# A change to a kernel

A Trainium2 kernel in Tile. Each change is traced through the code before it is run; then its result is given, and at the end why.

## The inputs

From the reference program:

~~~python
D_MODEL = 1024
BATCH = 1
SEQ = 512
DEPTH = 1
DEC_BATCH = 1
DEC_SEQ = 2048
PAST_LEN = 128
D_MIX = D_MODEL
D_A = D_MIX // 2
N_HEADS_A = 4
HEAD_A = D_A // N_HEADS_A
CHUNK_A = 128
D_B = D_MIX - D_A
N_HEADS_B = 4
HEAD_V_B = D_B // N_HEADS_B
D_K_B = D_B // 2
HEAD_K_B = D_K_B // N_HEADS_B
GATE_RANK = 16
GATE_NORMALIZER = 16.0
CHUNK_B = 64
EPS = 1e-6
SPLITS = [D_A, D_A, D_A, D_K_B, D_K_B, D_B, D_B, GATE_RANK, GATE_RANK]
D_IN = sum(SPLITS)
kernel_name = "hybrid_gmlp_gla_bidir_encoder"
_first_inputs = setup_inputs
_narrow_inputs = setup_inputs
_drawn_inputs = setup_inputs
def setup_inputs(seed: int = 0) -> dict:
    key = jax.random.key(seed)
    ks = jax.random.split(key, 16)
    f32 = jnp.float32
    nrm = lambda k, shape, scale: jax.random.normal(k, shape, f32) * scale
    return {
        "x_prompt": nrm(ks[0], (BATCH, SEQ, D_MODEL), 1.0),
        "x_sample": nrm(ks[1], (DEC_BATCH, DEC_SEQ, D_MODEL), 1.0),
        "norm_pre": 1.0 + nrm(ks[2], (DEPTH, D_MODEL), 0.02),
        "w_in": nrm(ks[3], (DEPTH, D_MODEL, D_IN), D_MODEL ** -0.5),
        "w_sp": nrm(ks[4], (DEPTH, N_HEADS_A, CHUNK_A, CHUNK_A), 0.5 * CHUNK_A ** -0.5),
        "b_sp": 1.0 + nrm(ks[5], (DEPTH, N_HEADS_A, CHUNK_A), 0.02),
        "g_v_a": 1.0 + nrm(ks[6], (DEPTH, D_A), 0.02),
        "w_gk_fwd": nrm(ks[7], (DEPTH, GATE_RANK, D_K_B), GATE_RANK ** -0.5),
        "b_gk_fwd": nrm(ks[8], (DEPTH, D_K_B), 0.01),
        "w_gk_bwd": nrm(ks[9], (DEPTH, GATE_RANK, D_K_B), GATE_RANK ** -0.5),
        "b_gk_bwd": nrm(ks[10], (DEPTH, D_K_B), 0.01),
        "g_norm_b": 1.0 + nrm(ks[11], (DEPTH, HEAD_V_B), 0.02),
        "w_out": nrm(ks[12], (DEPTH, D_MIX, D_MODEL), D_MIX ** -0.5),
        "norm_post": 1.0 + nrm(ks[13], (DEPTH, D_MODEL), 0.02),
    }
def setup_inputs(seed=0):
    import zlib
    import numpy as np
    out = dict(_first_inputs(seed))
    spreads = {}
    factors = {'b_sp': 33.92,
     'g_v_a': 63.549,
     'b_gk_fwd': 29.659,
     'b_gk_bwd': 27.66,
     'g_norm_b': 19.428,
     'norm_post': 11.011}
    for name, (base, spread) in spreads.items():
        noise = np.random.default_rng([zlib.crc32(name.encode()), seed]).standard_normal(out[name].shape)
        drawn = base * np.exp(spread * noise) if base else spread * noise
        out[name] = __import__('jax').numpy.asarray(drawn.astype(out[name].dtype))
    for name, factor in factors.items():
        out[name] = (out[name] * factor).astype(out[name].dtype)
    return out
def setup_inputs(seed=0):
    out = dict(_narrow_inputs(seed))
    wider = {'b_sp': 5.27, 'g_v_a': 5.45, 'g_norm_b': 5.3, 'norm_post': 3.1}
    for name, times in wider.items():
        mean = out[name].mean()
        out[name] = (mean + times * (out[name] - mean)).astype(out[name].dtype)
    return out
def setup_inputs(seed=0):
    import zlib
    import numpy as np
    out = dict(_drawn_inputs(seed))
    spreads = {}
    factors = {}
    for name, (base, spread) in spreads.items():
        noise = np.random.default_rng([zlib.crc32(name.encode()), seed]).standard_normal(out[name].shape)
        drawn = base * np.exp(spread * noise) if base else spread * noise
        out[name] = __import__('jax').numpy.asarray(drawn.astype(out[name].dtype))
    for name, factor in factors.items():
        out[name] = (out[name] * factor).astype(out[name].dtype)
    return out
~~~

## The kernel

This version passes the check below.

~~~python
from contextlib import ExitStack
import concourse.bass as bass
import concourse.tile as tile
from concourse import bass_isa, mybir
from concourse._compat import with_exitstack
from concourse.masks import make_identity
F32 = mybir.dt.float32
F32R = mybir.dt.float32r
F16 = mybir.dt.float16
I32 = mybir.dt.int32
AF = mybir.ActivationFunctionType
ALU = mybir.AluOpType
AX = mybir.AxisListType
P = 128
D = 1024
KC = 8
BT = 512
NB = 5
H = 4
DK = 64
EPS = 1e-6
GN = 16.0
COL_U, COL_V, COL_Z, COL_Q, COL_VB, COL_ZB, COL_LR = 0, 512, 1024, 1536, 2048, 2560, 3072
XS = 1024.0
WS = 16384.0
VS = 512.0
@with_exitstack
def tile_hybrid_gmlp_gla(ctx: ExitStack, tc: tile.TileContext, x_prompt, x_sample, norm_pre, w_in,
                         w_sp, b_sp, g_v_a, w_gk_fwd, b_gk_fwd, w_gk_bwd, b_gk_bwd, g_norm_b,
                         w_out, norm_post, y_prompt, y_sample):
    nc = tc.nc
    PSUM = bass.MemoryType.PSUM
    cp = ctx.enter_context(tc.tile_pool(name="const", bufs=1))
    wp = ctx.enter_context(tc.tile_pool(name="wpool", bufs=6))
    hp = ctx.enter_context(tc.tile_pool(name="hpool", bufs=2))
    bp = ctx.enter_context(tc.tile_pool(name="big", bufs=3))
    xp = ctx.enter_context(tc.tile_pool(name="xpool", bufs=2))
    tp = ctx.enter_context(tc.tile_pool(name="temps", bufs=1))
    sp = ctx.enter_context(tc.tile_pool(name="small", bufs=3))
    dp = ctx.enter_context(tc.tile_pool(name="scratch", bufs=1, space=bass.MemoryType.DRAM))
    pj = ctx.enter_context(tc.tile_pool(name="ps_proj", bufs=2, space=PSUM))
    pt = ctx.enter_context(tc.tile_pool(name="ps_tr", bufs=2, space=PSUM))
    psx = ctx.enter_context(tc.tile_pool(name="ps_sc", bufs=1, space=PSUM))
    po = ctx.enter_context(tc.tile_pool(name="ps_out", bufs=2, space=PSUM))
    def xrows(t, n):
        if t < 512:
            return x_prompt[0, t:t + n, :]
        return x_sample[0, t - 512:t - 512 + n, :]
    def yrows(t, n):
        if t < 512:
            return y_prompt[0, t:t + n, :]
        return y_sample[0, t - 512:t - 512 + n, :]
    scr = [dp.tile([P, 4, 5, BT], F32, name=f"scr{b}", tag=f"scr{b}") for b in range(NB)]
    ident = cp.tile([P, P], F32, name="ident")
    make_identity(nc, ident)
    neghalf = cp.tile([P, 4], F32, name="neghalf")
    nc.vector.memset(neghalf, -0.5)
    npre = cp.tile([P, KC], F32, name="npre")
    nc.sync.dma_start(out=npre, in_=norm_pre[0].rearrange("(k p) -> p k", p=P))
    anp = cp.tile([P, KC], F32, name="anp")
    nc.scalar.activation(anp, npre, AF.Abs)
    ones1 = cp.tile([1, P], F32, name="ones1")
    nc.vector.memset(ones1, 1.0)
    early, mains, aux, late = [], [], [], []
    def step(tasks, rev=False):
        for g in list(reversed(tasks) if rev else tasks):
            if next(g, "end") == "end":
                tasks.remove(g)
    def slot(main=None, new=(), first=(), rev=False, bg=0):
        early.extend(first)
        aux.extend(new)
        step(mains)
        step(early)
        step(aux, rev)
        work(bg)
        if main is not None:
            mains.append(main)
            next(main)
        for f in late:
            f()
        late.clear()
    hT = [None] * NB
    def x_stats(xt, junk, name):
        ms = sp.tile([P, 1], F32, name=f"xms{name}", tag="xms")
        nc.scalar.activation(junk, xt, AF.Square, accum_out=ms)
        nc.vector.tensor_scalar(ms, ms, 1.0 / (D * XS * XS), EPS / (XS * XS), op0=ALU.mult, op1=ALU.add)
        nc.gpsimd.tensor_tensor(ms, ms, neghalf[:, 0:1], op=ALU.pow)
        return ms
    def g_xprep(b, i):
        xt = xp.tile([P, D], F32, name=f"x{b}_{i}", tag="x")
        nc.sync.dma_start(out=xt, in_=xrows(b * BT + i * P, P))
        yield
        xs = xp.tile([P, 2, D], F16, name=f"xs{b}_{i}", tag="x")
        ms = x_stats(xt, xs[:, 0, :], f"{b}_{i}")
        yield
        nc.scalar.activation(xs[:, 0, :], xt, AF.Copy, scale=ms)
        nc.vector.scalar_tensor_tensor(xs[:, 1, :], xt, ms, xs[:, 0, :], op0=ALU.mult, op1=ALU.subtract)
        yield
        if i == 0:
            hT[b] = hp.tile([P, KC, 2, BT], F16, name=f"hT{b}", tag="hT")
        for a in range(2):
            nc.sync.dma_start_transpose(out=hT[b][:, :, a, i * P:(i + 1) * P], in_=xs[:, a, :])
    def x0_transpose(i, xt):
        trs = []
        for j in range(2):
            tr = pt.tile([P, 4, P], F32, name=f"xtr{i}_{j}", tag="tr")
            for k in range(4):
                nc.tensor.transpose(tr[:, k, :], xt[:, (4 * j + k) * P:(4 * j + k + 1) * P], ident)
            trs.append(tr)
        return trs
    def x0_hi(i, trs):
        for j in range(2):
            nc.scalar.activation(hT[0][:, 4 * j:4 * j + 4, 0, i * P:(i + 1) * P], trs[j], AF.Copy)
    def x0_lo(i, trs, j):
        nc.vector.tensor_tensor(hT[0][:, 4 * j:4 * j + 4, 1, i * P:(i + 1) * P], trs[j],
                                hT[0][:, 4 * j:4 * j + 4, 0, i * P:(i + 1) * P], op=ALU.subtract)
    def pow2_below(m2, name):
        nc.vector.tensor_scalar(m2, m2, 1e-30, None, op0=ALU.max)
        e = sp.tile([m2.shape[0], 1], F32, name=f"e_{name}", tag=f"s_e{m2.shape[0]}", bufs=2)
        nc.vector.tensor_scalar(e.bitcast(I32), m2.bitcast(I32), 0x7F800000, None, op0=ALU.bitwise_and)
        return e
    def row_bound(mx, name):
        nc.vector.tensor_tensor(mx, mx, anp, op=ALU.mult)
        m1 = sp.tile([P, 1], F32, name=f"m1_{name}", tag="s_m1", bufs=2)
        nc.vector.tensor_reduce(m1, mx, axis=AX.X, op=ALU.max)
        return m1
    def all_max(m1, name):
        m2 = sp.tile([P, 1], F32, name=f"m2_{name}", tag="s_m2", bufs=2)
        nc.gpsimd.partition_all_reduce(m2, m1, channels=P, reduce_op=bass_isa.ReduceOp.max)
        return m2
    def scales(e, name):
        inv = sp.tile([P, 1], F32, name=f"inv_{name}", tag="s_inv", bufs=2)
        nc.vector.reciprocal(inv, e)
        nps = sp.tile([P, KC], F32, name=f"nps_{name}", tag="s_nps", bufs=3)
        nc.vector.tensor_scalar(nps, npre, inv, WS, op0=ALU.mult, op1=ALU.mult)
        ev = cp.tile([P, 1], F32, name=f"ev_{name}")
        nc.vector.tensor_scalar(ev, e, 1.0 / (XS * WS), None, op0=ALU.mult)
        return nps, ev
    w_rows = w_in[0].rearrange("(k p) c -> p k c", p=P)
    def split_k(hi, lo, r, s):
        nc.scalar.activation(hi, r, AF.Copy, scale=s)
        nc.vector.scalar_tensor_tensor(lo, r, s, hi, op0=ALU.mult, op1=ALU.subtract)
    raws, W, EV, EVH = {}, {}, {}, {}
    def wload(col, name, where):
        if where == "big8":
            raws[name] = []
            for j in range(2):
                r = bp.tile([P, 4, 512], F32, name=f"raw_{name}{j}", tag="big8")
                nc.sync.dma_start(out=r, in_=w_rows[:, 4 * j:4 * j + 4, col:col + 512])
                raws[name] += [r[:, k, :] for k in range(4)]
        else:
            pool, tag = (wp, "W") if where == "W" else (hp, "hT")
            r = pool.tile([P, KC, 512], F32, name=f"raw_{name}", tag=tag)
            for j in range(2):
                nc.sync.dma_start(out=r[:, 4 * j:4 * j + 4, :], in_=w_rows[:, 4 * j:4 * j + 4, col:col + 512])
            raws[name] = [r[:, k, :] for k in range(KC)]
    def g_wprep(name):
        mx = sp.tile([P, KC], F32, name=f"mx_{name}", tag="s_mx", bufs=2)
        junk = po.tile([P, 512], F32, name=f"absj_{name}", tag="ok")
        for k in range(0, KC, 2):
            nc.scalar.activation(junk, raws[name][k], AF.Abs, accum_out=mx[:, k:k + 1])
            nc.vector.tensor_reduce(mx[:, k + 1:k + 2], raws[name][k + 1], axis=AX.X, op=ALU.max,
                                    apply_absolute_value=True)
            yield
        m2 = all_max(row_bound(mx, name), name)
        yield
        nps, EV[name] = scales(pow2_below(m2, name), name)
        EVH[name] = cp.tile([P, 1], F32, name=f"evh_{name}")
        nc.vector.tensor_scalar(EVH[name], EV[name], DK ** -0.5 if name == "qk" else 0.5, None, op0=ALU.mult)
        w = wp.tile([P, KC, 2, 512], F16, name=f"w_{name}", tag="W")
        W[name] = w
        pool_k = () if name == "zb" else (2, 5)
        for k in pool_k:
            nc.gpsimd.tensor_tensor(raws[name][k], raws[name][k], nps[:, k:k + 1].to_broadcast([P, 512]), op=ALU.mult)
        for n, k in enumerate([k for k in range(KC) if k not in pool_k]):
            split_k(w[:, k, 0, :], w[:, k, 1, :], raws[name][k], nps[:, k:k + 1])
            yield
            if pool_k and n % 3 == 2:
                k = pool_k[n // 3]
                nc.scalar.activation(w[:, k, 0, :], raws[name][k], AF.Copy)
                nc.gpsimd.tensor_tensor(w[:, k, 1, :], raws[name][k], w[:, k, 0, :], op=ALU.subtract)
                yield
    background = []
    def work(n):
        for _ in range(n):
            while background and next(background[0], "end") == "end":
                background.pop(0)
    def load_lr():
        raws["lr"] = tp.tile([P, KC, 32], F32, name="raw_lr", tag="ga")
        nc.sync.dma_start(out=raws["lr"], in_=w_rows[:, :, COL_LR:COL_LR + 32])
    def g_wprep_lr():
        r = raws["lr"]
        mx = sp.tile([P, KC], F32, name="mx_lr", tag="s_mx", bufs=2)
        nc.vector.tensor_reduce(mx, r, axis=AX.X, op=ALU.max, apply_absolute_value=True)
        m2 = all_max(row_bound(mx, "lr"), "lr")
        yield
        nps, EV["lr"] = scales(pow2_below(m2, "lr"), "lr")
        w = cp.tile([P, KC, 64], F16, name="w_lr")
        W["lr"] = w
        nc.vector.tensor_tensor(r, r, nps.rearrange("p (k o) -> p k o", o=1).to_broadcast([P, KC, 32]), op=ALU.mult)
        nc.scalar.activation(w[:, :, 0:32], r, AF.Copy)
        nc.vector.tensor_tensor(w[:, :, 32:64], r, w[:, :, 0:32], op=ALU.subtract)
    C = {}
    def load_consts():
        C["wsp_raw"] = tp.tile([P, H, P], F32, name="wsp_raw", tag="pr")
        nc.sync.dma_start(out=C["wsp_raw"], in_=w_sp[0].rearrange("h i j -> i h j"))
        C["gk_raw"] = tp.tile([16, 2, H, DK], F32, name="gk_raw", tag="kt")
        nc.sync.dma_start(out=C["gk_raw"][:, 0], in_=w_gk_fwd[0].rearrange("r (h d) -> r h d", d=DK))
        nc.sync.dma_start(out=C["gk_raw"][:, 1], in_=w_gk_bwd[0].rearrange("r (h d) -> r h d", d=DK))
        bgk = C["bgk"] = cp.tile([P, H], F32, name="bgk")
        nc.sync.dma_start(out=bgk[0:64], in_=b_gk_fwd[0].rearrange("(h p) -> p h", p=DK))
        nc.sync.dma_start(out=bgk[64:128], in_=b_gk_bwd[0].rearrange("(h p) -> p h", p=DK))
        bsp = C["bsp"] = cp.tile([P, H, P], F32, name="bsp")
        nc.sync.dma_start(out=bsp, in_=b_sp[0].partition_broadcast(P))
        gv = C["gv"] = cp.tile([P, H], F32, name="gv")
        nc.sync.dma_start(out=gv, in_=g_v_a[0].rearrange("(h p) -> p h", p=P))
        gnorm = C["gnorm"] = cp.tile([P, 1], F32, name="gnorm")
        nc.sync.dma_start(out=gnorm, in_=g_norm_b[0].rearrange("(p o) -> p o", o=1))
    def g_consts():
        jlec = cp.tile([P, P], F32, name="jlec")
        nc.gpsimd.memset(jlec, 1.0)
        nc.gpsimd.affine_select(out=jlec, in_=jlec, compare_op=ALU.is_ge, fill=0.0, base=0,
                                pattern=[[1, P]], channel_multiplier=-1)
        C["jmask"] = jlec.bitcast(I32).rearrange("p (o c) -> p o c", o=1).to_broadcast([P, H, P])
        C["smask"] = smask = cp.tile([P, 2 * BT], F16, name="smask")
        nc.gpsimd.memset(smask, 1.0)
        nc.gpsimd.memset(smask.rearrange("p (c t) -> p c t", t=P)[:, :, 0:1], 0.0)
        gk_hi = tp.tile([16, 2, H, DK], F32R, name="gk_hi", tag="ob")
        nc.vector.tensor_copy(gk_hi, C["gk_raw"])
        gk_lo = tp.tile([16, 2, H, DK], F32R, name="gk_lo", tag="S")
        nc.vector.tensor_tensor(gk_lo, C["gk_raw"], gk_hi.bitcast(F32), op=ALU.subtract)
        wgs = tp.tile([P, H, 2, DK], F32, name="wgs", tag="t3")
        nc.gpsimd.memset(wgs, 0.0)
        yield
        for d in range(2):
            for j, part in enumerate((gk_hi, gk_lo, gk_hi)):
                r0 = 64 * d + 16 * j
                nc.sync.dma_start(out=wgs[r0:r0 + 16, :, d, :], in_=part[:, d].bitcast(F32))
        yield
        wg = C["wg"] = cp.tile([P, H, 2, DK], F32R, name="wg")
        nc.vector.tensor_copy(wg, wgs)
    def g_consts_sp():
        m_sp = sp.tile([P, 1], F32, name="m_sp", tag="s_m1", bufs=2)
        nc.vector.tensor_reduce(m_sp, C["wsp_raw"], axis=AX.XY, op=ALU.max, apply_absolute_value=True)
        m2 = all_max(m_sp, "sp")
        yield
        e_sp = pow2_below(m2, "sp")
        s_sp = sp.tile([P, 1], F32, name="s_sp", tag="s_inv", bufs=2)
        nc.vector.reciprocal(s_sp, e_sp)
        nc.vector.tensor_scalar(s_sp, s_sp, WS, None, op0=ALU.mult)
        nc.vector.tensor_scalar(C["gv"], C["gv"], e_sp, 1.0 / (WS * VS), op0=ALU.mult, op1=ALU.mult)
        wtr = pt.tile([P, H, P], F32, name="wtr", tag="tr")
        def mm():
            for h in range(H):
                nc.tensor.transpose(wtr[:, h, :], C["wsp_raw"][:, h, :], ident)
        late.append(mm)
        yield
        wspT = C["wspT"] = cp.tile([P, H, 2, P], F16, name="wspT")
        split_k(wspT[:, :, 0, :], wspT[:, :, 1, :], wtr, s_sp)
    ab = cp.tile([P, 2, 4 * NB, H], F32, name="ab")
    wst = cp.tile([P, 4 * NB, H], F32, name="wst")
    U = cp.tile([P, H, P], F32, name="U")
    def proj_tok(b, i, w, name):
        ps = pj.tile([P, 512], F32, name=name, tag="pj")
        n = 0
        for k in range(KC):
            for a, c in ((0, 0), (0, 1), (1, 0)):
                nc.tensor.matmul(ps, lhsT=hT[b][:, k, a, i * P:(i + 1) * P], rhs=w[:, k, c, :],
                                 start=(n == 0), stop=(n == 3 * KC - 1))
                n += 1
        return ps
    def proj_ch(b, w, col, name):
        ps = pj.tile([P, 512], F32, name=name, tag="pj")
        n = 0
        for k in range(KC):
            for a, c in ((0, 0), (1, 0), (0, 1)):
                nc.tensor.matmul(ps, lhsT=w[:, k, c, col:col + P], rhs=hT[b][:, k, a, :],
                                 start=(n == 0), stop=(n == 3 * KC - 1))
                n += 1
        return ps
    va = [None] * NB
    vb = [None] * NB
    QE = [None] * NB
    KE = [None] * NB
    lrs = [None] * NB
    ev_v = [None, None]
    def v_stats(b, i, ps, tag):
        v = tp.tile([P, 512], F32, name=f"vf{b}_{i}", tag=tag)
        for j in range(2):
            hs = slice(256 * j, 256 * (j + 1))
            nc.scalar.activation(v[:, hs], ps[:, hs], AF.Gelu_apprx_tanh, scale=ev_v[j])
        st = sp.tile([P, 6], F32, name=f"vst{b}_{i}", tag="vst")
        nc.vector.bn_stats(st, v)
        mv = sp.tile([P, 2], F32, name=f"vmv{b}_{i}", tag="vmv", bufs=4)
        nc.vector.bn_aggr(mv, st)
        rs = sp.tile([P, 1], F32, name=f"vrs{b}_{i}", tag="vrs", bufs=4)
        nc.vector.tensor_scalar(rs, mv[:, 1:2], 1.0 / (VS * VS), EPS / (VS * VS), op0=ALU.mult, op1=ALU.add)
        nc.gpsimd.tensor_tensor(rs, rs, neghalf[:, 0:1], op=ALU.pow)
        return v, mv, rs
    def v_split(b, i, v, mv, rs):
        if i == 0:
            va[b] = tp.tile([P, 4, 2, 512], F16, name=f"va{b}", tag="va")
        nc.vector.tensor_scalar(v, v, mv[:, 0:1], rs, op0=ALU.subtract, op1=ALU.mult)
        hi, lo = va[b][:, i, 0, :], va[b][:, i, 1, :]
        nc.scalar.activation(hi, v, AF.Copy)
        nc.gpsimd.tensor_tensor(lo, v, hi, op=ALU.subtract)
    def g_v(b, i):
        ps = proj_tok(b, i, W["v"], f"pv{b}_{i}")
        yield
        v = v_stats(b, i, ps, ("gu", "th")[i % 2])
        yield
        v_split(b, i, *v)
    gus = {}
    def g_u(b, h):
        pu = proj_ch(b, W["u"], h * P, f"pu{b}_{h}")
        yield
        gus[b, h] = tp.tile([P, BT], F32, name=f"gu{b}_{h}", tag=("gu", "gm", "ga", "gs")[h] if b == 0 else "gu")
        nc.scalar.activation(gus[b, h], pu, AF.Gelu_apprx_tanh, scale=EV["u"])
    def g_z(b, h):
        pz = proj_ch(b, W["z"], h * P, f"pz{b}_{h}")
        yield
        th = tp.tile([P, 4, P], F32, name=f"th{b}_{h}", tag="th")
        t = th.rearrange("p c t -> p (c t)")
        nc.scalar.activation(t, pz, AF.Tanh, scale=EVH["z"])
        nc.vector.scalar_tensor_tensor(t, t, 1.0, pz, op0=ALU.add, op1=ALU.mult)
        nc.gpsimd.tensor_tensor(t, t, gus[b, h], op=ALU.mult)
        sv = pt.tile([P, 4, P], F32, name=f"sv{b}_{h}", tag="tr")
        def mm():
            for i in range(4):
                for n, (a, c) in enumerate(((0, 0), (0, 1), (1, 0))):
                    nc.tensor.matmul(sv[:, i, :], lhsT=va[b][:, i, a, h * P:(h + 1) * P], rhs=C["wspT"][:, h, c, :],
                                     start=(n == 0), stop=(n == 2))
        late.append(mm)
        yield
        t3 = tp.tile([P, 4, P], F32, name=f"t3{b}_{h}", tag="t3")
        nc.vector.scalar_tensor_tensor(t3, sv, C["gv"][:, h:h + 1],
                                       C["bsp"][:, h:h + 1, :].to_broadcast([P, 4, P]), op0=ALU.mult, op1=ALU.add)
        nc.vector.scalar_tensor_tensor(t3, th, EVH["z"], t3, op0=ALU.mult, op1=ALU.mult)
        yield
        nc.sync.dma_start(out=scr[b][:, :, 4, h * P:(h + 1) * P], in_=t3)
    def g_zb(b, i):
        ps = proj_tok(b, i, W["zb"], f"pzb{b}_{i}")
        yield
        th = tp.tile([P, BT], F32, name=f"tb{b}_{i}", tag=("t3", "kt")[i % 2])
        nc.scalar.activation(th, ps, AF.Tanh, scale=EVH["zb"])
        nc.vector.scalar_tensor_tensor(th, th, 1.0, ps, op0=ALU.add, op1=ALU.mult)
        yield
        nc.sync.dma_start(out=scr[b][:, i, 2, :], in_=th)
    def g_vb(b, i):
        ps = proj_tok(b, i, W["vb"], f"pvb{b}_{i}")
        yield
        if i == 0:
            vb[b] = bp.tile([P, 4, 512], F32, name=f"vb{b}", tag="big8")
        nc.scalar.activation(vb[b][:, i, :], ps, AF.Copy, scale=EV["vb"])
    def g_qk(b, c):
        ps = proj_ch(b, W["qk"], c * P, f"pqk{b}_{c}")
        yield
        dst = QE[b] if c < 2 else KE[b]
        s = EVH["qk"] if c < 2 else EV["qk"]
        for hh in range(2):
            h = 2 * (c % 2) + hh
            for d in range(2):
                o = dst[64 * d:64 * d + 64, h, :]
                nc.vector.scalar_tensor_tensor(o, ps[64 * hh:64 * hh + 64, :], s[64 * d:64 * d + 64], o,
                                               op0=ALU.mult, op1=ALU.mult)
        yield
        if c == 1:
            for i in range(4):
                nc.sync.dma_start(out=scr[b][:, i, 1, :].rearrange("p (h t) -> p h t", t=P),
                                  in_=QE[b][:, :, i * P:(i + 1) * P])
    def g_lr(b):
        plr = pt.tile([P, 4, 64], F32, name=f"plr{b}", tag="tr")
        def mm():
            for i in range(4):
                for k in range(KC):
                    for a in range(2):
                        n = 64 if a == 0 else 32
                        nc.tensor.matmul(plr[:, i, 0:n], lhsT=hT[b][:, k, a, i * P:(i + 1) * P],
                                         rhs=W["lr"][:, k, 0:n], start=(k == 0 and a == 0),
                                         stop=(k == KC - 1 and a == 1))
        late.append(mm)
        yield
        t = tp.tile([P, 4, 2, 2, 16], F32, name=f"lrt{b}", tag="gm")
        nc.scalar.activation(t.rearrange("p i a d r -> p i (a d r)"), plr, AF.Copy, scale=EV["lr"])
        l = tp.tile([P, 4, 2, 16], F32, name=f"lrl{b}", tag="ga")
        nc.vector.tensor_tensor(l, t[:, :, 0], t[:, :, 1], op=ALU.add)
        sk = tp.tile([P, 4, 2, 4, 16], F32, name=f"lrk{b}", tag="gs")
        nc.gpsimd.memset(sk[:, :, :, 3, :], 0.0)
        nc.vector.tensor_copy(sk[:, :, :, 0, :].bitcast(F32R), l)
        nc.gpsimd.tensor_copy(sk[:, :, :, 1, :], sk[:, :, :, 0, :])
        nc.vector.tensor_tensor(sk[:, :, :, 2, :].bitcast(F32R), l, sk[:, :, :, 0, :], op=ALU.subtract)
        tr = pt.tile([P, 4, P], F32, name=f"lrtr{b}", tag="tr")
        def tr_mm():
            for i in range(4):
                nc.tensor.transpose(tr[:, i, :], sk[:, i].rearrange("p d g r -> p (d g r)"), ident)
        late.append(tr_mm)
        yield
        o = tp.tile([P, 4, P], F32R, name=f"lr{b}", tag="lrs")
        nc.scalar.activation(o[0:64], tr[0:64], AF.Copy)
        nc.vector.tensor_copy(o[64:128, :, ::-1], tr[64:128])
        lrs[b] = o
    def g_gates(b):
        A = QE[b] = bp.tile([P, H, BT], F32, name=f"QE{b}", tag="big8")
        M = KE[b] = bp.tile([P, H, BT], F32, name=f"KE{b}", tag="big8")
        def gate(h):
            ps = pt.tile([P, 512], F32, name=f"pg{b}_{h}", tag="tr")
            def mm():
                nc.tensor.matmul(ps, lhsT=C["wg"][:, h].rearrange("p g d -> p (g d)"),
                                 rhs=lrs[b].rearrange("p c t -> p (c t)"), start=True, stop=True)
            late.append(mm)
            return ps
        def evac(h, ps):
            bias = C["bgk"][:, h:h + 1]
            nc.scalar.activation(A[:, h, :], ps, AF.Abs, bias=bias)
            nc.vector.tensor_scalar(M[:, h, :], ps, bias, 0.0, op0=ALU.add, op1=ALU.min)
        pg = [gate(0), gate(1)]
        yield
        evac(0, pg[0])
        evac(1, pg[1])
        pg = [gate(2), gate(3)]
        yield
        evac(2, pg[0])
        evac(3, pg[1])
        nc.scalar.activation(A, A, AF.Exp, scale=-1.0)
        yield
        nc.scalar.activation(A, A, AF.Ln, bias=1.0)
        yield
        Av = A.rearrange("p h (c t) -> p h c t", t=P)
        Mv = M.rearrange("p h (c t) -> p h c t", t=P)
        for h in (0, 2):
            nc.vector.tensor_tensor(M[:, h:h + 2], A[:, h:h + 2], M[:, h:h + 2], op=ALU.subtract)
            nc.vector.tensor_tensor_scan(A[:, h:h + 2].rearrange("p h t -> p (h t)"), C["smask"],
                                         M[:, h:h + 2].rearrange("p h t -> p (h t)"), 0.0, op0=ALU.mult, op1=ALU.add)
            if h == 0:
                yield
        mid = Av[:, :, :, 63:64]
        for h in (0, 2):
            nc.gpsimd.tensor_tensor(Mv[64:128, h:h + 2], Av[64:128, h:h + 2, :, ::-1],
                                    mid[64:128, h:h + 2].to_broadcast([64, 2, 4, P]), op=ALU.subtract)
        nc.vector.tensor_tensor(Mv[0:64], Av[0:64], mid[0:64].to_broadcast([64, H, 4, P]), op=ALU.subtract)
        abv = ab[:, :, 4 * b:4 * b + 4, :].rearrange("p a c (h o) -> p a h c o", o=1)
        nc.vector.tensor_copy(abv[:, 0], mid)
        nc.vector.tensor_tensor(abv[:, 1], Av[:, :, :, 127:128], mid, op=ALU.subtract)
        yield
        nc.scalar.activation(A, M, AF.Exp, scale=-1.0 / GN)
        nc.scalar.activation(M, M, AF.Exp, scale=1.0 / GN)
        abb = ab[:, :, 4 * b:4 * b + 4, :]
        nc.scalar.activation(abb, abb, AF.Exp, scale=-1.0 / GN)
        g0 = 4 * b + (1 if b < 2 else 0)
        g1 = 4 * b + 4
        nc.vector.tensor_tensor(wst[0:64, g0:g1, :], ab[0:64, 0, g0:g1, :], ab[0:64, 1, g0 - 1:g1 - 1, :],
                                op=ALU.mult)
        if b == 0:
            nc.vector.tensor_tensor(wst[64:128, 0:3, :], ab[64:128, 0, 0:3, :], ab[64:128, 1, 1:4, :], op=ALU.mult)
        if b == NB - 1:
            nc.vector.tensor_tensor(wst[64:128, 4:19, :], ab[64:128, 0, 4:19, :], ab[64:128, 1, 5:20, :],
                                    op=ALU.mult)
    def decay_row(rows, g):
        n = rows.stop - rows.start
        return wst[rows, g, :].rearrange("p (h o) -> p h o", o=1).to_broadcast([n, H, P])
    def g_gla(b, i):
        g = 4 * b + i
        first = g in (0, 4)
        f, r = slice(0, 64), slice(64, 128)
        tk = slice(i * P, (i + 1) * P)
        X = psx.tile([P, H, P], F32, name=f"X{g}", tag="X")
        Y = psx.tile([P, H, P], F32, name=f"Y{g}", tag="Y")
        tr = pt.tile([P, H, P], F32, name=f"ktr{g}", tag="tr")
        def mm():
            for h in range(H):
                nc.tensor.matmul(X[:, h, :], lhsT=KE[b][f, h, tk], rhs=QE[b][f, h, tk], start=True, stop=True)
                nc.tensor.matmul(Y[:, h, :], lhsT=KE[b][r, h, tk], rhs=QE[b][r, h, tk], start=True, stop=True)
            for h in range(H):
                nc.tensor.transpose(tr[:, h, :], KE[b][:, h, tk], ident)
        late.append(mm)
        yield
        pr = tp.tile([P, H, P], F32, name=f"pr{g}", tag="pr")
        kt = tp.tile([P, H, P], F32, name=f"kt{g}", tag="kt")
        nc.scalar.activation(pr, Y, AF.Copy)
        nc.vector.copy_predicated(pr, C["jmask"], X)
        nc.scalar.activation(kt, tr, AF.Copy)
        yield
        S = tp.tile([P, H, P], F32, name=f"S{g}", tag="S")
        if first:
            nc.gpsimd.memset(S[f], 0.0)
        else:
            nc.gpsimd.tensor_tensor(S[f], U[f], decay_row(f, g), op=ALU.mult)
        kv = po.tile([P, H, P], F32, name=f"kv{g}", tag="ok")
        o = po.tile([P, H, P], F32, name=f"o{g}", tag="ok")
        def kv_mm():
            for h in range(H):
                nc.tensor.matmul(kv[:, h, :], lhsT=kt[:, h, :], rhs=vb[b][:, i, h * P:(h + 1) * P],
                                 start=True, stop=True)
            for h in range(H):
                nc.tensor.matmul(o[:, h, :], lhsT=pr[:, h, :], rhs=vb[b][:, i, h * P:(h + 1) * P],
                                 start=True, stop=True)
        late.append(kv_mm)
        yield
        if first:
            nc.vector.tensor_copy(U[f], kv[f])
        else:
            nc.vector.tensor_tensor(U[f], kv[f], S[f], op=ALU.add)
        nc.scalar.activation(S[r], kv[r], AF.Copy)
        ob = tp.tile([P, H, P], F32, name=f"ob{g}", tag="ob")
        nc.scalar.activation(ob, o, AF.Copy)
        yield
        nc.sync.dma_start(out=scr[b][:, i, 3, :], in_=S)
        nc.sync.dma_start(out=scr[b][:, i, 0, :], in_=ob)
    wo = {}
    npost = []
    R3 = {}
    def g_wout(n, half, j):
        r = xp.tile([P, 2, 512], F32, name=f"wor{n}_{half}_{j}", tag="x")
        k0 = 4 * half + 2 * j
        nc.sync.dma_start(out=r, in_=w_out[0].rearrange("(k p) c -> p k c", p=P)[:, k0:k0 + 2, n * 512:(n + 1) * 512])
        yield
        if j == 0:
            wo[n, half] = wp.tile([P, 4, 2, 512], F32R, name=f"wo{n}_{half}", tag="W")
        w = wo[n, half]
        hi = w[:, 2 * j:2 * j + 2, 0, :]
        nc.scalar.activation(hi, r, AF.Copy)
        nc.vector.tensor_tensor(w[:, 2 * j:2 * j + 2, 1, :], r, hi.bitcast(F32), op=ALU.subtract)
    def g_npost():
        for n in range(2):
            t = tp.tile([P, 512], F32, name=f"npost{n}", tag=("lrs", "gs")[n])
            nc.sync.dma_start(out=t, in_=norm_post[0, n * 512:(n + 1) * 512].partition_broadcast(P))
            npost.append(t)
        yield
    order = [3, 2, 1, 0] + list(range(4 * NB - 1, 3, -1))
    NT = len(order)
    def g_out(t, brief=False):
        g = order[t]
        b, i = g // 4, g % 4
        last = g in (3, 4 * NB - 1)
        if t % 3 == 1:
            L = wp.tile([P, 5, 512], F32, name=f"L{g}", tag="W")
        else:
            L = hp.tile([P, 5, 512], F32, name=f"L{g}", tag="hT")
        nc.sync.dma_start(out=L, in_=scr[b][:, i])
        yield
        if not brief:
            yield
        r = slice(64, 128)
        kvb = L[r, 3, :].rearrange("p (h e) -> p h e", e=P)
        if last:
            nc.vector.tensor_copy(U[r], kvb)
            nc.vector.memset(kvb, 0.0)
        else:
            tmp = tp.tile([P, H, P], F32, name=f"ub{g}", tag="ga")
            nc.vector.tensor_tensor(tmp[r], U[r], decay_row(r, g), op=ALU.mult)
            if g not in (0, 4):
                nc.vector.tensor_tensor(U[r], tmp[r], kvb, op=ALU.add)
            nc.scalar.activation(kvb, tmp[r], AF.Copy)
        ps = po.tile([P, H, P], F32, name=f"oi{g}", tag="ok")
        def mm():
            for h in range(H):
                nc.tensor.matmul(ps[:, h, :], lhsT=L[:, 1, h * P:(h + 1) * P], rhs=L[:, 3, h * P:(h + 1) * P],
                                 start=True, stop=True)
        late.append(mm)
        yield
        o = L[:, 0, :].rearrange("p (h e) -> p h e", e=P)
        nc.vector.tensor_tensor(o, o, ps, op=ALU.add)
        sq = tp.tile([P, H, P], F32, name=f"sq{g}", tag="gm")
        nc.gpsimd.tensor_tensor(sq, o, o, op=ALU.mult)
        if not brief:
            yield
        ms = sp.tile([P, H], F32, name=f"oms{g}", tag="oms")
        nc.vector.tensor_reduce(ms, sq, axis=AX.X, op=ALU.add)
        nc.vector.tensor_scalar(ms, ms, 1.0 / P, EPS, op0=ALU.mult, op1=ALU.add)
        nc.gpsimd.tensor_tensor(ms, ms, neghalf, op=ALU.pow)
        OT = R3["OT"][:, t % 2]
        oa = L[:, 4, :].rearrange("p (k t) -> p k t", t=P)
        nc.scalar.activation(OT[:, 0:4, 0, :], oa, AF.Copy)
        nc.vector.tensor_tensor(OT[:, 0:4, 1, :], oa, OT[:, 0:4, 0, :].bitcast(F32), op=ALU.subtract)
        nc.vector.tensor_scalar(ms, ms, EVH["zb"], None, op0=ALU.mult)
        for h in range(H):
            nc.vector.scalar_tensor_tensor(o[:, h, :], o[:, h, :], ms[:, h:h + 1], L[:, 2, h * P:(h + 1) * P],
                                           op0=ALU.mult, op1=ALU.mult)
        tr = pt.tile([P, H, P], F32, name=f"otr{g}", tag="tr")
        def tr_mm():
            for h in range(H):
                nc.tensor.transpose(tr[:, h, :], o[:, h, :], ident)
        late.append(tr_mm)
        yield
        nc.scalar.activation(OT[:, 4:8, 0, :], tr, AF.Copy, scale=C["gnorm"])
        nc.vector.scalar_tensor_tensor(OT[:, 4:8, 1, :], tr, C["gnorm"], OT[:, 4:8, 0, :].bitcast(F32),
                                       op0=ALU.mult, op1=ALU.subtract)
    ys = {}
    def g_main(t, n):
        g = order[t]
        OT = R3["OT"][:, t % 2]
        ps = pj.tile([P, 512], F32, name=f"py{g}_{n}", tag="pj")
        m = 0
        for k in range(KC):
            w = wo[n, k // 4]
            for a, c in ((0, 0), (0, 1), (1, 0)):
                nc.tensor.matmul(ps, lhsT=OT[:, k, a, :], rhs=w[:, k % 4, c, :],
                                 start=(m == 0), stop=(m == 3 * KC - 1))
                m += 1
        if n == 0:
            if t == 0:
                R3["xres"] = tp.tile([P, 2, D], F32, name="xres", tag="va")
            nc.sync.dma_start(out=R3["xres"][:, t % 2, :], in_=xrows(g * P, P))
        yield
        if n == 0:
            ys[g] = (xp.tile([P, D], F32, name=f"y{g}", tag="x"), sp.tile([P, 2], F32, name=f"yms{g}", tag="yms"))
        y, ms = ys[g]
        junk = tp.tile([P, 512], F16, name=f"junk{g}_{n}", tag="gu")
        nc.scalar.activation(junk, ps, AF.Square, accum_out=ms[:, n:n + 1])
        nc.vector.tensor_tensor(y[:, n * 512:(n + 1) * 512], ps, npost[n], op=ALU.mult)
        if n == 0:
            return
        r = sp.tile([P, 1], F32, name=f"yr{g}", tag="yr")
        nc.vector.tensor_tensor(r, ms[:, 0:1], ms[:, 1:2], op=ALU.add)
        nc.vector.tensor_scalar(r, r, 1.0 / D, EPS, op0=ALU.mult, op1=ALU.add)
        nc.gpsimd.tensor_tensor(r, r, neghalf[:, 0:1], op=ALU.pow)
        if t < NT - 1:
            yield
        for n in range(2):
            cs = slice(n * 512, (n + 1) * 512)
            nc.vector.scalar_tensor_tensor(y[:, cs], y[:, cs], r, R3["xres"][:, t % 2, cs], op0=ALU.mult, op1=ALU.add)
            if t == NT - 1:
                nc.sync.dma_start(out=yrows(g * P, P)[:, cs], in_=y[:, cs])
        if t < NT - 1:
            yield
            nc.sync.dma_start(out=yrows(g * P, P), in_=y)
    ctx.enter_context(tc.manual_schedule())
    hT[0] = hp.tile([P, KC, 2, BT], F16, name="hT0", tag="hT")
    W["v"] = wp.tile([P, KC, 2, 512], F16, name="w_v", tag="W")
    x01 = []
    rawv = []
    def load_v(j):
        r = bp.tile([P, KC, 256], F32, name=f"raw_v{j}", tag="big8")
        for k in (0, 4):
            nc.sync.dma_start(out=r[:, k:k + 4, :], in_=w_rows[:, k:k + 4, COL_V + 256 * j:COL_V + 256 * (j + 1)])
        rawv.append(r)
    def load_x(i):
        xt = xp.tile([P, D], F32, name=f"x0_{i}", tag="x")
        nc.sync.dma_start(out=xt, in_=xrows(i * P, P))
        x01.append(xt)
    load_x(0)
    load_v(0)
    load_x(1)
    x23 = bp.tile([P, 2, D], F32, name="x23", tag="big8")
    nc.sync.dma_start(out=x23, in_=x_prompt[0, 2 * P:4 * P, :].rearrange("(i p) c -> p i c", p=P))
    xs0 = [x01[0], x01[1], x23[:, 0, :], x23[:, 1, :]]
    load_v(1)
    load_lr()
    wload(COL_ZB, "zb", "W")
    load_consts()
    wload(COL_VB, "vb", "W")
    def sq0(i):
        return x_stats(xs0[i].rearrange("p (k c) -> p k c", c=P), hT[0][:, :, 0, i * P:(i + 1) * P], f"0_{i}")
    def maxv(j, k, mx):
        nc.vector.tensor_reduce(mx[:, k:k + 4], rawv[j][:, k:k + 4, :], axis=AX.X, op=ALU.max,
                                apply_absolute_value=True)
    pv = [pj.tile([P, 512], F32, name="pv0_0", tag="pj"), pj.tile([P, 512], F32, name="pv0_1", tag="pj"),
          psx.tile([P, 512], F32, name="pv0_2", tag="X"), psx.tile([P, 512], F32, name="pv0_3", tag="Y")]
    def v0_mm(i, j, k):
        cs = slice(256 * j, 256 * (j + 1))
        for n, (a, c) in enumerate(((0, 0), (0, 1), (1, 0))):
            nc.tensor.matmul(pv[i][:, cs], lhsT=hT[0][:, k, a, i * P:(i + 1) * P], rhs=W["v"][:, k, c, cs],
                             start=(k == 0 and n == 0), stop=(k == KC - 1 and n == 2))
    def v0_split(j, k, nps):
        cs = slice(256 * j, 256 * (j + 1))
        split_k(W["v"][:, k, 0, cs], W["v"][:, k, 1, cs], rawv[j][:, k, :], nps[:, k:k + 1])
    ms0 = sq0(0)
    mx = sp.tile([P, KC], F32, name="mx_v0", tag="s_mx", bufs=2)
    maxv(0, 0, mx)
    nc.scalar.activation(xs0[0], xs0[0], AF.Copy, scale=ms0)
    t0 = x0_transpose(0, xs0[0])
    maxv(0, 4, mx)
    x0_hi(0, t0)
    m1 = row_bound(mx, "v0")
    tm = po.tile([1, P], F32, name="tm_v", tag="ok")
    nc.tensor.transpose(tm, m1, ident)
    ms1 = sq0(1)
    m2 = sp.tile([1, 1], F32, name="m2_v0", tag="s_m21", bufs=1)
    nc.vector.tensor_reduce(m2, tm, axis=AX.X, op=ALU.max)
    e1 = pow2_below(m2, "v0")
    eb = po.tile([P, 1], F32, name="eb_v", tag="ok")
    nc.tensor.matmul(eb, lhsT=ones1, rhs=e1, start=True, stop=True)
    x0_lo(0, t0, 0)
    e0 = sp.tile([P, 1], F32, name="e_v0", tag="s_e128", bufs=2)
    nc.vector.tensor_copy(e0, eb)
    nps, ev_v[0] = scales(e0, "v0")
    x0_lo(0, t0, 1)
    nc.vector.tensor_scalar(xs0[1], xs0[1], ms1, None, op0=ALU.mult)
    t1 = x0_transpose(1, xs0[1])
    for k in range(KC):
        v0_split(0, k, nps)
        v0_mm(0, 0, k)
    x0_hi(1, t1)
    x0_lo(1, t1, 0)
    x0_lo(1, t1, 1)
    for k in range(KC):
        v0_mm(1, 0, k)
    lrw = g_wprep_lr()
    next(lrw)
    ms2 = sq0(2)
    ms3 = sq0(3)
    mx = sp.tile([P, KC], F32, name="mx_v1", tag="s_mx", bufs=2)
    maxv(1, 0, mx)
    nc.vector.tensor_scalar(xs0[2], xs0[2], ms2, None, op0=ALU.mult)
    t2 = x0_transpose(2, xs0[2])
    maxv(1, 4, mx)
    m2 = all_max(row_bound(mx, "v1"), "v1")
    x0_hi(2, t2)
    x0_lo(2, t2, 0)
    x0_lo(2, t2, 1)
    nps, ev_v[1] = scales(pow2_below(m2, "v1"), "v1")
    next(lrw, None)
    nc.vector.tensor_scalar(xs0[3], xs0[3], ms3, None, op0=ALU.mult)
    for k in range(KC):
        v0_mm(2, 0, k)
    t3 = x0_transpose(3, xs0[3])
    for k in range(4):
        v0_split(1, k, nps)
    x0_hi(3, t3)
    x0_lo(3, t3, 0)
    x0_lo(3, t3, 1)
    for k in range(4, KC):
        v0_split(1, k, nps)
    for k in range(KC):
        v0_mm(3, 0, k)
    def g_v0(i0):
        for i in (i0, i0 + 1):
            for k in range(KC):
                v0_mm(i, 1, k)
        yield
        for i in (i0, i0 + 1):
            v = v_stats(0, i, pv[i], ("gu", "th", "S", "ob")[i])
            aux.append(g_v0_split(i, 1 if i < 2 else i - 1, v))
    def g_v0_split(i, wait, v):
        for _ in range(wait):
            yield
        v_split(0, i, *v)
    b = 0
    background.append(g_wprep("zb"))
    slot(g_v0(0), first=[g_lr(b)], new=[g_consts()], bg=5)
    work(14)
    slot(g_v0(2))
    wload(COL_Q, "qk", "hT")
    wload(COL_U, "u", "W")
    background.append(g_wprep("vb"))
    slot(g_zb(b, 0), bg=3)
    slot(g_zb(b, 1), first=[g_gates(b)], bg=5)
    slot(g_zb(b, 2), bg=4)
    slot(g_zb(b, 3), bg=3)
    background.append(g_wprep("qk"))
    slot(g_vb(b, 0), bg=4)
    slot(g_vb(b, 1), bg=5, new=[g_consts_sp()])
    slot(g_vb(b, 2), bg=2)
    slot(g_vb(b, 3), bg=5)
    wload(COL_Z, "z", "hT")
    background.append(g_wprep("u"))
    slot(g_qk(b, 0), bg=6)
    slot(g_qk(b, 2), bg=4)
    slot(g_qk(b, 1), bg=4)
    slot(g_qk(b, 3), bg=4)
    background.append(g_wprep("z"))
    slot(g_u(b, 0), new=[g_gla(b, 0)], bg=4)
    slot(g_u(b, 1), new=[g_xprep(1, 0)], bg=4)
    slot(g_u(b, 2), new=[g_gla(b, 1)], bg=4)
    slot(g_u(b, 3), new=[g_xprep(1, 1)], bg=5)
    slot(g_z(b, 0), new=[g_gla(b, 2)])
    slot(g_z(b, 1), new=[g_xprep(1, 2)])
    slot(g_z(b, 2), new=[g_gla(b, 3)])
    slot(g_z(b, 3), new=[g_xprep(1, 3)])
    for b in range(1, NB):
        units = ([g_v(b, i) for i in range(4)] + [g_zb(b, i) for i in range(4)] + [g_vb(b, i) for i in range(4)]
                 + [g_qk(b, c) for c in (0, 2, 1, 3)] + [f(b, h) for h in range(H) for f in (g_u, g_z)])
        extra = {}
        gates = {0: [g_lr(b)], 4: [g_gates(b)]}
        if b == 1:
            gates = {3: [g_lr(b)], 6: [g_gates(b)]}
        def at(s, *gens):
            extra.setdefault(s, []).extend(gens)
        for i, s in enumerate((16, 18, 20, 22)):
            at(s, g_gla(b, i))
        if b < NB - 1:
            for i, s in enumerate((1, 6, 11, 15)):
                at(s, g_xprep(b + 1, i))
        else:
            for s, (n, half, j) in ((4, (0, 0, 0)), (5, (0, 0, 1)), (8, (0, 1, 0)), (9, (0, 1, 1)),
                                    (22, (1, 0, 0)), (22, (1, 0, 1)), (23, (1, 1, 0)), (23, (1, 1, 1))):
                at(s, g_wout(n, half, j))
            at(14, g_npost())
            at(17, g_out(0))
            at(19, g_out(1))
        for s, u in enumerate(units):
            if b == NB - 1 and s == 17:
                R3["OT"] = wp.tile([P, 2, KC, 2, P], F32R, name="OT", tag="W")
            slot(u, new=extra.get(s, ()), first=gates.get(s, ()))
    for s in range(2 * NT):
        t, n = s // 2, s % 2
        new = []
        if s == 0:
            new = [g_out(2, brief=True), g_out(3)]
        elif n == 0 and t + 3 < NT:
            new = [g_out(t + 3)]
        slot(g_main(t, n), new=new, rev=s > 2)
    for _ in range(4):
        slot()
_INS = ["x_prompt", "x_sample", "norm_pre", "w_in", "w_sp", "b_sp", "g_v_a", "w_gk_fwd", "b_gk_fwd",
        "w_gk_bwd", "b_gk_bwd", "g_norm_b", "w_out", "norm_post"]
_OUTS = [((1, 512, 1024), "float32"), ((1, 2048, 1024), "float32")]
def kernel(**inputs):
    import numpy as _np
    import concourse.bacc as _bacc
    import concourse.tile as _tile
    from concourse import mybir as _mybir
    from concourse.bass_utils import run_bass_kernel_spmd as _run
    nc = _bacc.Bacc("TRN2", target_bir_lowering=False, num_devices=1)
    arrays, args = {}, []
    for name in _INS:
        a = _np.ascontiguousarray(inputs[name])
        arrays[f"in_{name}_dram"] = a
        args.append(nc.dram_tensor(f"in_{name}_dram", a.shape, _mybir.dt.from_np(a.dtype), kind="ExternalInput").ap())
    for i, (shape, dtype) in enumerate(_OUTS):
        dt = _mybir.dt.from_np(_np.dtype(dtype))
        args.append(nc.dram_tensor(f"out_{i}_dram", shape, dt, kind="ExternalOutput").ap())
    with _tile.TileContext(nc) as tc:
        tile_hybrid_gmlp_gla(tc, *args)
    r = _run(nc, [arrays], core_ids=[0])
    got = tuple(r.results[0][f"out_{i}_dram"] for i in range(len(_OUTS)))
    return got
~~~

## The check

Each version is built for the chip and then run in the instruction-level simulator with its race detector on. The run must end, and the outputs must be finite and agree with the reference within bounds. A version can fail by a data race, a semaphore race, a deadlock, NaN or inf, wrong values, a read of memory that it has not written, or a refusal by the build. The simulator fills memory that was never written with NaN and refuses most reads of bytes that still belong to an earlier tile. Tile gives a tile its slot at its first write; tiles of one tag take their slots in the order in which the code first writes them, while other ready work may be reordered; a deadlock over slots is found when the kernel is built. The race detector takes semaphore waits and drains, with what follows from them, as order. Queue order serves between TensorE's matmuls and transposes, except in the row-tile case below; on another engine it does not order a compute instruction's write after an earlier compute instruction's read, whatever the distance. It also counts as data races, when nothing orders them, two engines on one PSUM bank and 32-partition quadrant, reads included; two matmuls from different row tiles of one tiling mode into one bank and quadrant; and two Pool instructions in which different Q7 cores both read or both write the same 16 partitions, the cores being counted from each operand's start partition. A wait on an engine's compute instruction covers its earlier compute instructions. Most reads of SBUF or PSUM bytes last written under another tensor's name are refused, padding included.

## Change 1, to the kernel above

~~~diff
--- before.py
+++ after.py
@@ -100,6 +100,12 @@
             hT[b] = hp.tile([P, KC, 2, BT], F16, name=f"hT{b}", tag="hT")
         for a in range(2):
             nc.sync.dma_start_transpose(out=hT[b][:, :, a, i * P:(i + 1) * P], in_=xs[:, a, :])
+    def x_split(b, i, xt, ms):
+        xs = xp.tile([P, 2, D], F16, name=f"xs{b}_{i}", tag="x")
+        nc.scalar.activation(xs[:, 0, :], xt, AF.Copy, scale=ms)
+        nc.vector.scalar_tensor_tensor(xs[:, 1, :], xt, ms, xs[:, 0, :], op0=ALU.mult, op1=ALU.subtract)
+        for a in range(2):
+            nc.sync.dma_start_transpose(out=hT[b][:, :, a, i * P:(i + 1) * P], in_=xs[:, a, :])
     def x0_transpose(i, xt):
         trs = []
         for j in range(2):
@@ -675,6 +681,7 @@
     tm = po.tile([1, P], F32, name="tm_v", tag="ok")
     nc.tensor.transpose(tm, m1, ident)
     ms1 = sq0(1)
+    ms23 = [sq0(2), sq0(3)]
     m2 = sp.tile([1, 1], F32, name="m2_v0", tag="s_m21", bufs=1)
     nc.vector.tensor_reduce(m2, tm, axis=AX.X, op=ALU.max)
     e1 = pow2_below(m2, "v0")
@@ -695,57 +702,51 @@
     x0_lo(1, t1, 1)
     for k in range(KC):
         v0_mm(1, 0, k)
+    for i in (2, 3):
+        x_split(0, i, xs0[i], ms23[i - 2])
+    mx = sp.tile([P, KC], F32, name="mx_v1", tag="s_mx", bufs=2)
+    maxv(1, 0, mx)
+    maxv(1, 4, mx)
+    m2 = all_max(row_bound(mx, "v1"), "v1")
+    nps, ev_v[1] = scales(pow2_below(m2, "v1"), "v1")
+    for i in (2, 3):
+        for k in range(KC):
+            v0_mm(i, 0, k)
+    for k in range(KC):
+        v0_split(1, k, nps)
     lrw = g_wprep_lr()
     next(lrw)
-    ms2 = sq0(2)
-    ms3 = sq0(3)
-    mx = sp.tile([P, KC], F32, name="mx_v1", tag="s_mx", bufs=2)
-    maxv(1, 0, mx)
-    nc.vector.tensor_scalar(xs0[2], xs0[2], ms2, None, op0=ALU.mult)
-    t2 = x0_transpose(2, xs0[2])
-    maxv(1, 4, mx)
-    m2 = all_max(row_bound(mx, "v1"), "v1")
-    x0_hi(2, t2)
-    x0_lo(2, t2, 0)
-    x0_lo(2, t2, 1)
-    nps, ev_v[1] = scales(pow2_below(m2, "v1"), "v1")
+    background.append(g_wprep("zb"))
+    work(4)
     next(lrw, None)
-    nc.vector.tensor_scalar(xs0[3], xs0[3], ms3, None, op0=ALU.mult)
-    for k in range(KC):
-        v0_mm(2, 0, k)
-    t3 = x0_transpose(3, xs0[3])
-    for k in range(4):
-        v0_split(1, k, nps)
-    x0_hi(3, t3)
-    x0_lo(3, t3, 0)
-    x0_lo(3, t3, 1)
-    for k in range(4, KC):
-        v0_split(1, k, nps)
-    for k in range(KC):
-        v0_mm(3, 0, k)
-    def g_v0(i0):
-        for i in (i0, i0 + 1):
-            for k in range(KC):
-                v0_mm(i, 1, k)
-        yield
-        for i in (i0, i0 + 1):
-            v = v_stats(0, i, pv[i], ("gu", "th", "S", "ob")[i])
-            aux.append(g_v0_split(i, 1 if i < 2 else i - 1, v))
-    def g_v0_split(i, wait, v):
-        for _ in range(wait):
+    work(1)
+    consts = g_consts()
+    next(consts)
+    next(consts)
+    def v1_mm(i):
+        for k in range(KC):
+            v0_mm(i, 1, k)
+    vst = []
+    for i in range(4):
+        v1_mm(i)
+        vst.append(v_stats(0, i, pv[i], ("gu", "th", "S", "ob")[i]))
+        if i == 1:
+            work(8)
+    def g_v0_split(i):
+        yield
+        if i > 1:
             yield
-        v_split(0, i, *v)
+        v_split(0, i, *vst[i])
     b = 0
-    background.append(g_wprep("zb"))
-    slot(g_v0(0), first=[g_lr(b)], new=[g_consts()], bg=5)
-    work(14)
-    slot(g_v0(2))
+    aux.extend([consts] + [g_v0_split(i) for i in range(4)])
+    early.append(g_lr(b))
+    slot()
     wload(COL_Q, "qk", "hT")
     wload(COL_U, "u", "W")
     background.append(g_wprep("vb"))
     slot(g_zb(b, 0), bg=3)
-    slot(g_zb(b, 1), first=[g_gates(b)], bg=5)
-    slot(g_zb(b, 2), bg=4)
+    slot(g_zb(b, 1), bg=5)
+    slot(g_zb(b, 2), first=[g_gates(b)], bg=4)
     slot(g_zb(b, 3), bg=3)
     background.append(g_wprep("qk"))
     slot(g_vb(b, 0), bg=4)
~~~

### Trace

1. The diff, hunk by hunk.
- Adds `x_split`: an F16 tile `xs` [P,2,D] in `xp`, tag "x" (bufs=2), ScalarE hi, VectorE lo, two DMA transposes into `hT[b]`.
- Adds `ms23 = [sq0(2), sq0(3)]` after `sq0(1)`: tag "xms" (bufs=3), junk writes into `hT[0]`.
- Prologue: rows 2 and 3 go through `x_split` instead of PE transposes; `g_wprep_lr`, `g_wprep("zb")` and `g_consts` are stepped by hand; `v_stats` runs inline on tags gu, th, S, ob; `work(14)` goes, and `work(4)`, `work(1)`, `work(8)` come in.
- One empty `slot()` replaces two; `g_gates` moves from the `g_zb(b,1)` slot to the `g_zb(b,2)` slot.

2. Tag "xms", three slots. The order is ms0, ms1, ms2, ms3. ms3 needs the slot of ms0, whose last reader is `activation(xs0[0], xs0[0], AF.Copy, scale=ms0)`, written earlier in the code. The slot is free in time. `sq0(2)` and `sq0(3)` read `x23`, loaded before them.

3. Tag "x", two slots, held by x0_0 and x0_1. Their last readers are `x0_transpose(0)` and `x0_transpose(1)`, both ahead of `x_split`. xs0_2 and xs0_3 take those slots; each is 2·1024·2 = 4096 bytes, equal to [P,D] F32. The source `x23` is in "big8", unscaled now, and `scale=ms` applies the scale once. The four transposes write columns 256:384 and 384:512 of both halves of `hT[0]` before `v0_mm(2,0,k)`. All are issued from `nc.sync`, so they form one transpose stream, F16, into SBUF. The junk in half 0 is overwritten within one tile, so the dependency is tracked.

4. How many steps does `g_wprep("zb")` need? Four yields in the max loop (next 1 to 4), one after `all_max` (next 5). Next 6 runs `scales`, sets `EV["zb"]`, `W["zb"]`, and splits k=0. With `pool_k = ()` there are 8 splits, k=0..7, at next 6 to 13. `work(4)` + `work(1)` + `work(8)` = 13. All eight splits are emitted before `g_zb(b,0)`. The generator stays in `background`, paused at its last yield.

5. Does that leftover delay "vb"? In `work`, the `while` pops a finished generator and calls `next` on the following one in the same unit, so nothing is lost. `g_wprep("vb")` has 5 + 6 + 2 = 13 yields; bg 3+5+4+3 = 15 covers them before `g_vb(b,0)`.

6. Tags s_mx, s_m2, s_nps. Order: mx_v0, mx_v1, mx_lr, mx_zb, each consumed by `row_bound` before the tile two places later. m2_v1 is consumed at once by `pow2_below`. m2_lr is made at `next(lrw)` and consumed at the second `next`; m2_zb comes at `work(1)` after that. nps_v0, nps_v1, nps_lr, nps_zb over three slots: nps_v0 is finished after its splits. `junk` on tag "ok" needs the slot of `tm`, already read by the reduce.

7. `g_consts` against `v_stats` on one-slot tags. First `next(consts)`: `gk_hi` on tag "ob", `gk_lo` on tag "S", `wgs` on "t3". Second `next`: the six DMAs read `gk_hi` and `gk_lo`, their last readers. Then vf0_2 takes "S" and vf0_3 takes "ob", after those DMAs. The third step, `tensor_copy(wg, wgs)`, runs in the empty `slot()`, which frees "t3" before `tb0_0`. `smask` and `jmask` are set at the first step.

8. PSUM groups in `pv[i]`. Columns 0:256 form a finished group before the start of the group on 256:512. The Trainium skill, PSUM, states that a first matmul clears the bits over the bank but leaves the data, so the first half stays readable. `W["v"]` columns 256:512 are all split before `v1_mm`. `ev_v[0]` and `ev_v[1]` are both set before `v_stats`. pv0 and pv1 on tag "pj" are released by their Gelu reads before `g_zb` asks for the slots.

9. Small tags in `v_stats`: "vst" has 3 slots and is consumed at once by `bn_aggr`; "vmv" and "vrs" have `bufs=4` for four live tiles.

10. The slots by hand. S0 is the empty slot; Z0 to Z3 are the zb slots.
- S0: `g_lr` step 1 (`plr`, matmuls in `late`; `W["lr"]` is set already). consts ends. Each `g_v0_split` reaches its first yield.
- Z0: `g_lr` step 2 (tags gm, ga, gs; "ga" was held by `raw_lr`, finished). `v_split(0)` creates `va[0]` at i == 0, then `v_split(1)`.
- Z1: `g_lr` step 3 sets `lrs[0]`. `v_split(2)` and `v_split(3)` run, freeing S and ob.
- Z2: `g_gates` step 1; the late matmul reads `lrs[0]` and `C["wg"]`, both set.
All four `va` slices are written long before `g_z`.

11. Do the gates finish before `g_qk`? Z2 step 1, Z3 step 2 (evac 0, 1), V0 step 3 (evac 2, 3, Exp), V1 Ln, V2 scan of h=0, V3 scan of h=2 and subtractions, Q0 the final Exps. In Q0 `g_qk(b,0)` only emits matmuls; its read of `QE` comes in the next slot's `step(mains)`, after the Exps. The margin is one slot and it holds.

12. Tag "big8", three slots: raw_v0, x23, raw_v1, all finished in the prologue. QE and KE are first written at Z3, and `vb[0]` at V1. Three live tiles, three slots.

13. Tag "tr", two slots, with the shifted gates. `plr` is read at Z0, `lrtr` at Z1. pg0 and pg1 are written late in Z2 and read in Z3; pg2 and pg3 are written late in Z3 and read in V0. `g_consts_sp` starts at V1, creates `wtr` at V2 and reads it at V3. No third tile is live. Its "s_m2" tile lives V1 to V2 on the unchanged schedule: qk's `all_max` is also near there, two slots for two tiles.

14. Tags "W" (six) and "hT" (two). W: w_v, raw_zb, raw_vb, w_zb, raw_u, w_vb makes six; raw_zb is released by the splits in `work(8)`, before w_qk. hT: hT0 and raw_qk. `wload` on the sync queue now follows S0 and needs only free slots.

15. Engine and PSUM legality. The `x_split` operands are SBUF tiles starting at partition 0; the destination slices start at 512 and 768 bytes, multiples of 32. In `work(4)` ScalarE alone writes the bank of `junk`. Numerically the hi/lo F16 split of x·ms gives the same two-term form as `x0_hi`/`x0_lo`.

16. Weighing. Every generator count works out exactly: 13 steps for zb, gates finished one slot before their reader, one-slot tags handed over in code order. The riskiest new access is `g_zb(b,0)` reading `W["zb"][:, 7]`, closed by `work(8)` at i == 1, which emits the thirteenth step. Next is the read of `hT[0]` after the DMA transposes, covered by tile dependencies. The forecast is a pass.

Verdict before the run: it passes the check (chance of passing: 82 in 100).

### Result

The version passed the check.

## Why change 1 passed

A near version deadlocked:

~~~text
DeadlockException: Deadlock detected!
Tile gk_hi_583 (needed by I-584, InstTensorCopy from kernel.py::235) is waiting for a slot of tag 'ob' of pool 'temps' (bufs=1); all of that tag's slots are held by vf0_3_566.
If the tiles on a line above must be live at the same time, raise bufs= for their tag or give some of them another tag.
  line 821, in kernel: with _tile.TileContext(nc) as tc:
~~~

From that version to this one:

~~~diff
--- before.py
+++ after.py
@@ -721,4 +721,7 @@
     next(lrw, None)
     work(1)
+    consts = g_consts()
+    next(consts)
+    next(consts)
     def v1_mm(i):
         for k in range(KC):
@@ -736,5 +739,5 @@
         v_split(0, i, *vst[i])
     b = 0
-    aux.extend([g_consts()] + [g_v0_split(i) for i in range(4)])
+    aux.extend([consts] + [g_v0_split(i) for i in range(4)])
     early.append(g_lr(b))
     slot()
~~~

The change moves `v_stats` inline, so `vf0_2` and `vf0_3` take the one-slot tags "S" and "ob" in the prologue. `g_consts` uses the same tags for `gk_lo` and `gk_hi`. By Tile's rule, tiles of one tag are first written in code order, and a slot passes on only after the holder's last access.

In the near version `g_consts()` first ran in the empty `slot()`, after `vf0_3` had taken "ob". The message shows this: `gk_hi_583`, needed by I-584, waits for tag 'ob', held by `vf0_3_566`. I-584 is `nc.vector.tensor_copy(gk_hi, C["gk_raw"])`. The slot is freed only by `v_split(0, 3)`, emitted two slots later, whose `tensor_scalar(v, v, ...)` is also on VectorE. Under `tc.manual_schedule()` it likely stands behind the stalled copy; the message does not name that half of the cycle. The build found it, so no program resulted.

The passing version steps the generator twice before the `v1_mm` loop: `consts = g_consts()`, `next(consts)`, `next(consts)`. The first step writes `gk_hi` and `gk_lo`; the second issues the six DMAs into `wgs`, their last readers. Those DMAs need nothing from `v_split`, so both slots are released before `vf0_2` and `vf0_3` ask. The original kernel was protected likewise: `g_consts()` began in the `g_v0(0)` slot, and `vf0_3` came two slots later.

The trace in hindsight. Step 7 decided it: both `next(consts)` calls finish with `gk_hi` and `gk_lo` before `vf0_3` and `vf0_2` take "ob" and "S". Step 16 ranked `W["zb"]` as riskiest; the near run points to step 7's handover instead.

Step 13 holds on a recount: `g_wprep("qk")` joins `background` only after the `g_zb(b, 3)` slot, takes four steps in V0, and reaches `all_max` in V1, while the `m2` of `g_consts_sp` is live from V1 to V2; two tiles share the two slots.

The simulator pass agrees with the zb count of 13 and the gate timing; a chip run was not run.

To carry over. When a change moves the first write of a tile on a `bufs=1` tag earlier, list every tile of that tag in code order and check, stepping generators by hand, that no holder's last access stands behind the next tile's first write, be it in an engine's order under `tc.manual_schedule()` or through what it reads.
